# A change to a kernel

A Trainium2 kernel in Tile for eight cores. Each change is traced through the code before it is run; then its result is given, and at the end why.

## The inputs

From the reference program:

~~~python
D_MODEL = 2048
BATCH = 1
SEQ = 256
DEPTH = 1
MIX_WIDTH = D_MODEL
POOL_WIDTH = MIX_WIDTH // 2
POOL_WINDOWS = (2, 4, 8, 16)
POOL_GROUP = POOL_WIDTH // len(POOL_WINDOWS)
ATTN_WIDTH = MIX_WIDTH - POOL_WIDTH
HEAD_DIM = 128
N_HEADS = ATTN_WIDTH // HEAD_DIM
DILATED_PATTERNS = ((128, 1), (512, 4), (2048, 16))
MAX_WINDOW = max(w for w, _ in DILATED_PATTERNS)
Q_BLOCK = 128
IN_WIDTH = POOL_WIDTH + 3 * ATTN_WIDTH
D_FF = 4 * D_MODEL
NORM_EPS = 1e-6
kernel_name = "hybrid_pool_dilated_attn_block"
_drawn_inputs = setup_float32
def setup_float32(seed: int = 0) -> dict:
    key = jax.random.key(0)
    ks = jax.random.split(key, 12)
    f32 = jnp.float32
    x = jax.random.normal(ks[0], (BATCH, SEQ, D_MODEL), f32)
    norm_mix_g = 1.0 + 0.05 * jax.random.normal(ks[1], (DEPTH, D_MODEL), f32)
    w_in = jax.random.normal(ks[2], (DEPTH, D_MODEL, IN_WIDTH), f32) * D_MODEL ** -0.5
    pool_w = jax.random.normal(ks[3], (DEPTH, len(POOL_WINDOWS), POOL_GROUP, POOL_GROUP), f32) * POOL_GROUP ** -0.5
    pool_scale = 1.0 + 0.1 * jax.random.normal(ks[4], (DEPTH, POOL_WIDTH), f32)
    pool_out_norm_g = 1.0 + 0.05 * jax.random.normal(ks[5], (DEPTH, POOL_WIDTH), f32)
    attn_out_norm_g = 1.0 + 0.05 * jax.random.normal(ks[6], (DEPTH, ATTN_WIDTH), f32)
    w_out = jax.random.normal(ks[7], (DEPTH, MIX_WIDTH, D_MODEL), f32) * MIX_WIDTH ** -0.5
    norm_mlp_g = 1.0 + 0.05 * jax.random.normal(ks[8], (DEPTH, D_MODEL), f32)
    w_up = jax.random.normal(ks[9], (DEPTH, D_MODEL, D_FF), f32) * D_MODEL ** -0.5
    w_down = jax.random.normal(ks[10], (DEPTH, D_FF, D_MODEL), f32) * D_FF ** -0.5
    norm_final_g = 1.0 + 0.05 * jax.random.normal(ks[11], (D_MODEL,), f32)
    return {"x": x, "norm_mix_g": norm_mix_g, "w_in": w_in, "pool_w": pool_w,
            "pool_scale": pool_scale, "pool_out_norm_g": pool_out_norm_g,
            "attn_out_norm_g": attn_out_norm_g, "w_out": w_out, "norm_mlp_g": norm_mlp_g,
            "w_up": w_up, "w_down": w_down, "norm_final_g": norm_final_g}
def setup_float32(seed=0):
    import zlib
    import numpy as np
    out = dict(_drawn_inputs(seed))
    spreads = {}
    factors = {}
    for name, (base, spread) in spreads.items():
        noise = np.random.default_rng([zlib.crc32(name.encode()), seed]).standard_normal(out[name].shape)
        drawn = base * np.exp(spread * noise) if base else spread * noise
        out[name] = __import__('jax').numpy.asarray(drawn.astype(out[name].dtype))
    for name, factor in factors.items():
        out[name] = (out[name] * factor).astype(out[name].dtype)
    return out
def setup_inputs():
    return {k: jnp.asarray(v).astype(jnp.bfloat16) for k, v in setup_float32(0).items()}
~~~

## The kernel

This version passes the check below.

~~~python
import ml_dtypes
import numpy as np
import concourse.bass as bass
from concourse import mybir
from concourse.libnrt import CoreAddress, get_dma_mask_from_physical, logical_to_physical_core_id
G8 = [list(range(8))]
BF = mybir.dt.bfloat16
F32 = mybir.dt.float32
ALU = mybir.AluOpType
ACT = mybir.ActivationFunctionType
AX = mybir.AxisListType
EPS = 1e-6
NEG = -1.0e30
PARTNERS = (4, 5, 6, 7, 1, 2, 3, 0)
def input_shard_spec():
    X = ("core_a", "core_b", "hbm")
    H = ("hbm", "core_a", "core_b")
    return {
        "x": (None, None, "hbm"),
        "norm_mix_g": (None, "hbm"),
        "w_in": (None, "hbm", None),
        "pool_w": (None, ("core_a", "core_b"), None, "hbm"),
        "pool_scale": (None, X),
        "pool_out_norm_g": (None, X),
        "attn_out_norm_g": (None, X),
        "w_out": (None, None, H),
        "norm_mlp_g": (None, H),
        "w_up": (None, None, X),
        "w_down": (None, X, None),
        "norm_final_g": (H,),
    }
def col_block(rank):
    return 4 * (rank % 2) + rank // 2
def rank_of_block(cb):
    return 2 * (cb % 4) + cb // 4
def attention_bias():
    p = np.arange(128)[:, None]
    j = np.arange(256)[None, :]
    d = 128 + p - j
    cnt = (d <= 128).astype(np.float64) + (d % 4 == 0) + (d % 16 == 0)
    cnt = np.where(d >= 0, cnt, 0)
    ln = np.where(cnt > 0, np.log(np.maximum(cnt, 1)), NEG)
    sl = 2.0 ** -np.arange(1, 9)
    return (ln[None] - sl[:, None, None] * d[None]).astype(np.float32)
def pool_operators():
    res = np.zeros((4, 128, 384))
    s = np.arange(128)[:, None]
    for g, w in enumerate((2, 4, 8, 16)):
        t = np.arange(256)[None, :]
        e = t - s
        res[g, :, 0:256] = ((e >= 0) & (e < w)) / np.minimum(t + 1, w) - (e == 0)
        e = e[:, 0:128]
        res[g, :, 256:384] = ((e >= 0) & (e < w)) / w - (e == 0)
    return res.astype(np.float32)
def kernel(tc, ins, outs):
    nc = tc.nc
    out = outs[0]
    V, S, P, T = nc.vector, nc.scalar, nc.gpsimd, nc.tensor
    c_bias = nc.inline_tensor(attention_bias().reshape(1024, 256))
    c_pool = nc.inline_tensor(pool_operators().reshape(512, 384).astype(ml_dtypes.bfloat16))
    c_idb = nc.inline_tensor(np.eye(128, dtype=np.float32).astype(ml_dtypes.bfloat16))
    steps = []
    def at(t, f):
        steps.append((t, len(steps), f))
    def run():
        for _, _, f in sorted(steps, key=lambda e: e[:2]):
            f()
        steps.clear()
    with tc.sbuf_pool(name="c", bufs=1) as cp, tc.sbuf_pool(name="w", bufs=1) as wp, tc.sbuf_pool(
        name="t", bufs=3
    ) as tp, tc.psum_pool(name="ps", bufs=8) as pp:
        pid_s = nc.sync.partition_id()
        pid_v = nc.vector.partition_id()
        def psum():
            return pp.tile([128, 512], F32, name="ps", tag="ps")
        def psum_b():
            return pp.tile([128, 1024], BF, name="psb", tag="ps")
        chain = []
        def load(dst, src, depth=3):
            i = nc.sync.dma_start(out=dst, in_=src)
            if depth and len(chain) >= depth:
                tc.add_manual_dep(
                    i.ins,
                    chain[-depth].ins.name,
                    mybir.DependencyInfo(mybir.DependencyClass.Sync, mybir.DependencyReason.DATA),
                    reason="pace the weight stream",
                )
            chain.append(i)
        x_sb = cp.tile([128, 2, 1024], BF, name="x_sb")
        idb = cp.tile([128, 128], BF, name="idb")
        gmv = cp.tile([8, 128], BF, name="gmv")
        vec = cp.tile([5, 128], BF, name="vec")
        nc.scalar.dma_start(out=gmv[:], in_=ins["norm_mix_g"][0].rearrange("(k p) -> k p", p=128))
        nc.sync.dma_start(out=idb[:], in_=c_idb[:, :])
        for b in range(2):
            nc.sync.dma_start(out=x_sb[:, b], in_=ins["x"][0, b * 128 : b * 128 + 128, :])
        w_in = ins["w_in"][0].rearrange("(k p) c -> p k c", p=128)
        wi = {}
        for n, off in (("q", 1024), ("k", 2048), ("v", 3072), ("u", 0)):
            for c in range(2):
                wi[n, c] = wp.tile([128, 4, 256], BF, name=f"wi_{n}{c}")
                load(wi[n, c][:], w_in[:, 4 * c : 4 * c + 4, bass.ds((pid_s // 2) * 256 + off, 256)], depth=4)
        for lo, n, key in ((0, 2, "norm_mlp_g"), (2, 1, "pool_scale"), (3, 1, "pool_out_norm_g"), (4, 1, "attn_out_norm_g")):
            nc.sync.dma_start(out=vec[lo : lo + n, :], in_=ins[key][0].rearrange("(k p) -> k p", p=128))
        bias = cp.tile([128, 256], F32, name="bias")
        load(bias[:], c_bias[bass.ds(pid_s * 128, 128), :])
        at_ = cp.tile([128, 384], BF, name="at")
        load(at_[:], c_pool[bass.ds((pid_s // 2) * 128, 128), :])
        pw = cp.tile([128, 2, 128], BF, name="pw")
        load(pw[:], ins["pool_w"][0, 0].rearrange("(p k) f -> p k f", k=2))
        w_o = ins["w_out"][0].rearrange("(k p) c -> p k c", p=128)
        wo = []
        for i in range(8):
            wo.append(wp.tile([128, 2, 256], BF, name=f"wo{i}"))
            load(wo[i][:], w_o[:, 2 * i : 2 * i + 2], depth=4)
        w_up = ins["w_up"][0].rearrange("(k p) c -> p k c", p=128)
        wu = {}
        for c in range(4):
            n = 2 if c < 2 else 4
            for i in range(16 // n):
                w = wp.tile([128, n, 256], BF, name=f"wu{c}_{i}")
                load(w[:], w_up[:, n * i : n * i + n, 256 * c : 256 * c + 256], depth=4)
                for k in range(n):
                    wu[c, n * i + k] = w[:, k]
        g3 = cp.tile([128, 256], BF, name="g3")
        load(g3[:], ins["norm_final_g"][:].unsqueeze(0).to_broadcast([128, 256]))
        w_dn = ins["w_down"][0].rearrange("(k p) c -> p k c", p=128)
        wd = {}
        bits = [pid_s % 2, (pid_s // 2) % 2, pid_s // 4]
        for j, m in enumerate(PARTNERS):
            flip = [(1 - bits[i]) if m >> i & 1 else bits[i] for i in range(3)]
            for i in range(2):
                wd[j, i] = wp.tile([128, 4, 256], BF, name=f"wd{j}_{i}")
                load(wd[j, i][:], w_dn[:, 4 * i : 4 * i + 4, bass.ds(flip[0] * 1024 + flip[1] * 256 + flip[2] * 512, 256)], depth=4)
        ssx = cp.tile([128, 2], F32, name="ssx")
        ssx_r = cp.tile([128, 2], F32, name="ssx_r")
        st = [cp.tile([128, 2, 3, 128], BF, name=f"st{b}") for b in range(2)]
        st_r = [cp.tile([128, 3, 128], BF, name=f"st_r{b}") for b in range(2)]
        us = [cp.tile([128, 256], BF, name=f"us{b}") for b in range(2)]
        us_r = [cp.tile([128, 256], BF, name=f"us_r{b}") for b in range(2)]
        yA = [cp.tile([128, 128], BF, name=f"yA{b}") for b in range(2)]
        yP = [cp.tile([128, 128], BF, name=f"yP{b}") for b in range(2)]
        yA_all = [cp.tile([128, 8, 128], BF, name=f"yAa{b}") for b in range(2)]
        yP_all = [cp.tile([128, 8, 128], BF, name=f"yPa{b}") for b in range(2)]
        ssy = [cp.tile([128, 2], F32, name=f"ssy{b}") for b in range(2)]
        ssy_all = [cp.tile([128, 8, 2], F32, name=f"ssya{b}") for b in range(2)]
        x1T = [[cp.tile([128, 128], BF, name=f"x1T{b}{c}") for c in range(2)] for b in range(2)]
        x1T_all = [[cp.tile([128, 8, 128], BF, name=f"x1Ta{b}{c}") for c in range(2)] for b in range(2)]
        ss2 = [cp.tile([128, 1], F32, name=f"ss2{b}") for b in range(2)]
        ss2_all = [cp.tile([128, 8, 1], F32, name=f"ss2a{b}") for b in range(2)]
        prt_in = {(b, j): cp.tile([128, 256], BF, name=f"prti{b}_{j}") for b in range(2) for j in range(7)}
        fin = [cp.tile([128, 256], BF, name=f"fin{b}") for b in range(2)]
        fin_all = [cp.tile([128, 8, 256], BF, name=f"fina{b}") for b in range(2)]
        ss3 = [cp.tile([128, 1], F32, name=f"ss3{b}") for b in range(2)]
        ss3_all = [cp.tile([128, 8, 1], F32, name=f"ss3a{b}") for b in range(2)]
        warm = cp.tile([128, 512], BF, name="warm")
        V.memset(warm[:], 0.0)
        mh = cp.tile([128, 2], F32, name="mh")
        V.memset(mh[:], -0.5)
        for b in range(2):
            V.memset(fin_all[b][:].rearrange("p r f -> p (r f)").bitcast(F32), 0.0)
            V.memset(ss3_all[b][:], 0.0)
        ones = cp.tile([128, 1], BF, name="ones")
        V.memset(ones[:], 1.0)
        eps = cp.tile([128, 1], F32, name="eps")
        V.memset(eps[:], EPS)
        actw = cp.tile([128, 1], F32, name="actw")
        S.activation(out=actw[:], in_=mh[:, 0:1], func=ACT.Exp)
        groups = [[ssx_r], *[[t] for t in st_r], *[[t] for t in us_r]]
        for b in range(2):
            groups += [[yA_all[b]], [yP_all[b]], [ssy_all[b]], [x1T_all[b][0]], [x1T_all[b][1]], [ss2_all[b]], [fin_all[b], ss3_all[b]]]
        groups += [[t] for t in prt_in.values()]
        sem_no = {id(t): i for i, g in enumerate(groups) for t in g}
        shared = [t[:] for g in groups for t in g]
        with tc.collective(replica_groups=G8, shared_outs=shared, sems=len(groups)) as cc, tc.manual_schedule(
            engines={mybir.EngineType.PE, mybir.EngineType.Activation, mybir.EngineType.DVE, mybir.EngineType.Pool}
        ):
            def sem(t):
                return cc.sems[sem_no[id(t)]]
            def gather(dst, src, pattern="R p f -> S p R f"):
                inc = cc.remote_dma_broadcast_einops(dst[:], src[:], remote_sem=sem(dst), repeat=pattern)
                cc.wait_inc(sem(dst), 16, acquire=[dst[:]])
            def arms():
                for arm in tc.SwitchCoreId([mybir.EngineType.Pool], n=256):
                    rank = arm.logical % 8
                    base = arm.logical - rank
                    me = logical_to_physical_core_id(arm.logical, arm.node_id_4)
                    def to(r, base=base, me=me, node=arm.node_id_4):
                        ph = logical_to_physical_core_id(base + r, node)
                        a = CoreAddress.from_physical(ph)
                        return dict(pid=a.pnc, routing_id=a.rid, dma_engine_mask=get_dma_mask_from_physical(me, ph))
                    def frm(r, base=base, me=me, node=arm.node_id_4):
                        return bin(get_dma_mask_from_physical(logical_to_physical_core_id(base + r, node), me)).count("1")
                    yield rank, to, frm
            def swap(dst, src_of):
                for rank, to, frm in arms():
                    cc.remote_dma(dst[:], src_of(rank ^ 1), remote_sem=sem(dst), **to(rank ^ 1))
                    cc.wait_inc(sem(dst), frm(rank ^ 1), acquire=[dst[:]])
            D = {}
            xT = [cp.tile([128, 8, 128], BF, name=f"xT{b}") for b in range(2)]
            xres = cp.tile([128, 2, 256], BF, name="xres")
            junk = cp.tile([128, 1024], BF, name="junk")
            def warmup():
                z = psum()
                T.matmul(z[:], lhsT=warm[:, 0:128], rhs=warm[:], start=True, stop=True)
            for i in range(5):
                at(9.0 + 0.4 * i, warmup)
            def gmt():
                pv = psum_b()
                T.transpose(pv[:, 0:8], gmv[:], idb[0:8, 0:8])
                gm = cp.tile([128, 8], F32, name="gm")
                V.tensor_copy(out=gm[:], in_=pv[:, 0:8])
                D["gm"] = gm
                idf = cp.tile([128, 128], F32, name="idf")
                P.tensor_copy(out=idf[:], in_=idb[:])
                D["idf"] = idf
            at(11.3, gmt)
            def vect():
                pv = psum_b()
                T.transpose(pv[:, 0:5], vec[:], idb[0:5, 0:5])
                vecT = cp.tile([128, 5], F32, name="vecT")
                V.tensor_copy(out=vecT[:], in_=pv[:, 0:5])
                pscg = cp.tile([128, 1], F32, name="pscg")
                V.tensor_tensor(out=pscg[:], in0=vecT[:, 2:3], in1=vecT[:, 3:4], op=ALU.mult)
                D.update(g2=vecT[:, 0:2], psc=vecT[:, 2:3], aog=vecT[:, 4:5], pscg=pscg)
                V.tensor_copy(out=xres[:], in_=x_sb[:, :, bass.ds((pid_v // 2) * 256, 256)])
            at(20.3, vect)
            def xt(b, t0):
                def tr():
                    pt = psum_b()
                    for k in range(8):
                        T.transpose(pt[:, k * 128 : k * 128 + 128], x_sb[:, b, k * 128 : k * 128 + 128], idb[:])
                    for h in range(2):
                        V.tensor_tensor(
                            out=xT[b][:, 4 * h : 4 * h + 4],
                            in0=pt[:, 512 * h : 512 * h + 512].rearrange("p (k t) -> p k t", k=4),
                            in1=D["gm"][:, 4 * h : 4 * h + 4].unsqueeze(2).to_broadcast([128, 4, 128]),
                            op=ALU.mult,
                        )
                    S.activation(out=junk[:], in_=x_sb[:, b], func=ACT.Square, scale=2048.0 ** -0.5, accum_out=ssx[:, b : b + 1])
                at(t0, tr)
            xt(0, 11.4)
            xt(1, 12.2)
            at(13.6, lambda: swap(ssx_r, lambda r: ssx[:]))
            def rx_():
                rx = cp.tile([128, 2], F32, name="rx")
                V.scalar_tensor_tensor(out=rx[:], in0=ssx[:], scalar=EPS, in1=ssx_r[:], op0=ALU.add, op1=ALU.add)
                P.tensor_tensor(out=rx[:], in0=rx[:], in1=mh[:], op=ALU.pow)
                rxs = cp.tile([128, 2], F32, name="rxs")
                V.tensor_scalar(out=rxs[:], in0=rx[:], scalar1=128.0 ** -0.5, scalar2=None, op0=ALU.mult)
                D.update(rx=rx, rxs=rxs)
            def rb_():
                z = psum()
                for b in range(2):
                    T.matmul(
                        z[:, b * 128 : b * 128 + 128], lhsT=D["rx"][:, b : b + 1].to_broadcast([128, 128]), rhs=D["idf"][:], start=True, stop=True
                    )
                rb = cp.tile([128, 256], F32, name="rb")
                V.tensor_copy(out=rb[:], in_=z[:, 0:256])
                D["rb"] = rb
            at(15.3, rx_)
            at(16.7, rb_)
            def proj(n, b, t0, evict):
                key = n, b
                def mms(i):
                    def go():
                        if i == 0:
                            D[key] = psum()
                        z = D[key]
                        if n in "qk":
                            hd, k2 = i // 4, i % 4 * 2
                            for k in (k2, k2 + 1):
                                T.matmul(
                                    z[:, hd * 128 : hd * 128 + 128],
                                    lhsT=wi[n, k // 4][:, k % 4, hd * 128 : hd * 128 + 128],
                                    rhs=xT[b][:, k],
                                    start=k == 0,
                                    stop=k == 7,
                                )
                        else:
                            T.matmul(z[:, 0:256], lhsT=xT[b][:, i], rhs=wi[n, i // 4][:, i % 4], start=i == 0, stop=i == 7)
                    return go
                for i in range(8):
                    at(t0 + 0.131 * i, mms(i))
                def ev():
                    z = D[key][:, 0:256]
                    evict(z)
                at(t0 + 1.1, ev)
            def heads(z):
                return z.rearrange("p (h t) -> p h t", h=2)
            def ev_q(b):
                return lambda z: S.activation(out=st[b][:, :, 0, :], in_=heads(z), func=ACT.Copy)
            def ev_k(b):
                return lambda z: V.tensor_tensor(
                    out=st[b][:, :, 1, :],
                    in0=heads(z),
                    in1=D["rb"][:, b * 128 : b * 128 + 128].unsqueeze(1).to_broadcast([128, 2, 128]),
                    op=ALU.mult,
                )
            def ev_v(b):
                return lambda z: S.activation(out=st[b][:, :, 2, :], in_=heads(z), func=ACT.Copy, scale=D["rx"][:, b : b + 1])
            def ev_u(b):
                return lambda z: S.activation(out=us[b][:], in_=z, func=ACT.Copy, scale=D["rx"][:, b : b + 1])
            qkv = [cp.tile([128, 3, 128], BF, name=f"qkv{b}") for b in range(2)]
            u_sb = [cp.tile([128, 256], BF, name=f"u_sb{b}") for b in range(2)]
            sq = [cp.tile([128, 2, 128], BF, name=f"sq{b}") for b in range(2)]
            d_sb = [cp.tile([128, 2, 128], BF, name=f"d_sb{b}") for b in range(2)]
            def attention(i, t0):
                nj = 128 * (i + 1)
                t = {}
                def add():
                    V.tensor_tensor(
                        out=qkv[i][:].unsqueeze(1), in0=st[i][:, bass.ds(pid_v % 2, 1)], in1=st_r[i][:].unsqueeze(1), op=ALU.add
                    )
                def scores():
                    t["s"] = psum()
                    for j in range(i + 1):
                        T.matmul(t["s"][:, j * 128 : j * 128 + 128], lhsT=qkv[i][:, 0], rhs=qkv[j][:, 1], start=True, stop=True)
                def biased():
                    t["sc"] = tp.tile([128, 256], F32, name="sc")
                    V.scalar_tensor_tensor(
                        out=t["sc"][:, 0:nj], in0=t["s"][:, 0:nj], scalar=D["rxs"][:, i : i + 1], in1=bias[:, 256 - nj : 256], op0=ALU.mult, op1=ALU.add
                    )
                    t["nm"] = tp.tile([128, 1], F32, name="nm")
                    V.reduce_max(out=t["nm"][:], in_=t["sc"][:, 0:nj], axis=AX.X, negate=True)
                def expo():
                    t["pr"] = tp.tile([128, 256], BF, name="pr")
                    t["den"] = tp.tile([128, 1], F32, name="den")
                    S.activation(out=t["pr"][:, 0:nj], in_=t["sc"][:, 0:nj], func=ACT.Exp, bias=t["nm"][:], accum_out=t["den"][:])
                def norm():
                    V.reciprocal(out=t["den"][:], in_=t["den"][:])
                    V.tensor_scalar(out=t["pr"][:, 0:nj], in0=t["pr"][:, 0:nj], scalar1=t["den"][:], scalar2=None, op0=ALU.mult)
                def trans():
                    t["pt"] = psum_b()
                    for j in range(i + 1):
                        T.transpose(t["pt"][:, j * 128 : j * 128 + 128], t["pr"][:, j * 128 : j * 128 + 128], idb[:])
                def tcopy():
                    t["pT"] = tp.tile([128, 256], BF, name="pT")
                    V.tensor_copy(out=t["pT"][:, 0:nj], in_=t["pt"][:, 0:nj])
                def values():
                    t["o"] = psum()
                    for j in range(i + 1):
                        T.matmul(t["o"][:, 0:128], lhsT=qkv[j][:, 2], rhs=t["pT"][:, j * 128 : j * 128 + 128], start=j == 0, stop=j == i)
                def done():
                    V.tensor_scalar(out=yA[i][:], in0=t["o"][:, 0:128], scalar1=D["aog"], scalar2=None, op0=ALU.mult)
                    S.activation(out=sq[i][:, 1], in_=t["o"][:, 0:128], func=ACT.Square)
                for dt, f in (
                    (0, add),
                    (0.35, scores),
                    (0.55, biased),
                    (1.2, expo),
                    (1.75, norm),
                    (2.05, trans),
                    (2.3, tcopy),
                    (2.6, values),
                    (2.9, done),
                    (3.2, lambda: gather(yA_all[i], yA[i])),
                ):
                    at(t0 + dt, f)
            def pool(b, t0):
                t = {}
                def add():
                    V.tensor_tensor(out=u_sb[b][:], in0=us[b][:], in1=us_r[b][:], op=ALU.add)
                def mix():
                    t["d"] = psum()
                    for c in range(2):
                        o = t["d"][:, c * 128 : c * 128 + 128]
                        for s in range(b + 1):
                            uc = u_sb[s][:].rearrange("p (f two) -> p two f", two=2)
                            lo = 256 if s else 128 * b
                            T.matmul(o, lhsT=uc[:, c], rhs=at_[:, lo : lo + 128], start=s == 0, stop=s == b)
                def dcopy():
                    S.activation(out=d_sb[b][:].rearrange("p a b -> p (a b)"), in_=t["d"][:, 0:256], func=ACT.Copy)
                def weigh():
                    t["y"] = psum()
                    for c in range(2):
                        T.matmul(t["y"][:, 0:128], lhsT=pw[:, c], rhs=d_sb[b][:, c], start=c == 0, stop=c == 1)
                def done():
                    V.tensor_scalar(out=yP[b][:], in0=t["y"][:, 0:128], scalar1=D["pscg"][:], scalar2=None, op0=ALU.mult)
                    S.activation(out=sq[b][:, 0], in_=t["y"][:, 0:128], func=ACT.Square, scale=D["psc"])
                for dt, f in (
                    (0, add),
                    (0.3, mix),
                    (0.6, dcopy),
                    (1.0, weigh),
                    (1.3, done),
                    (1.6, lambda: gather(yP_all[b], yP[b])),
                ):
                    at(t0 + dt, f)
            def ystats(b, t0):
                def go():
                    ss_ps = psum()
                    for n in range(2):
                        T.matmul(ss_ps[:, n : n + 1], lhsT=sq[b][:, n], rhs=ones[:], start=True, stop=True)
                    V.tensor_scalar(out=ssy[b][:], in0=ss_ps[:, 0:2], scalar1=1.0 / 1024, scalar2=EPS / 8, op0=ALU.mult, op1=ALU.add)
                    gather(ssy_all[b], ssy[b])
                at(t0, go)
            def swap_qkv(b):
                return lambda: swap(st_r[b], lambda r: st[b][:, r % 2].rearrange("p a t -> p (a t)"))
            def swap_u(b):
                return lambda: swap(us_r[b], lambda r: us[b][:])
            proj("q", 0, 13.7, ev_q(0))
            proj("q", 1, 14.75, ev_q(1))
            proj("k", 0, 15.8, ev_k(0))
            proj("v", 0, 16.9, ev_v(0))
            at(18.35, swap_qkv(0))
            proj("k", 1, 17.95, ev_k(1))
            proj("u", 0, 19.0, ev_u(0))
            at(20.45, swap_u(0))
            proj("v", 1, 20.1, ev_v(1))
            at(21.6, swap_qkv(1))
            proj("u", 1, 21.2, ev_u(1))
            at(22.7, swap_u(1))
            attention(0, 19.7)
            pool(0, 21.7)
            ystats(0, 23.7)
            attention(1, 22.9)
            pool(1, 24.0)
            ystats(1, 26.4)
            x1 = [cp.tile([128, 256], F32, name=f"x1_{b}") for b in range(2)]
            def out_proj(b, tA, tP):
                t = {}
                def ry_():
                    ry_s = cp.tile([128, 2], F32, name=f"ry_s{b}")
                    V.reduce_sum(out=ry_s[:], in_=ssy_all[b][:].rearrange("p r f -> p f r"), axis=AX.X)
                    P.tensor_tensor(out=ry_s[:], in0=ry_s[:], in1=mh[:], op=ALU.pow)
                    t["ry"] = ry_s
                def mms(n):
                    def go():
                        if "o" not in t:
                            t["o"] = psum()
                        for k in range(8):
                            kk = n * 8 + k
                            T.matmul(
                                t["o"][:, n * 256 : n * 256 + 256],
                                lhsT=(yP_all, yA_all)[n][b][:, k],
                                rhs=wo[kk // 2][:, kk % 2],
                                start=k == 0,
                                stop=k == 7,
                            )
                    return go
                def first():
                    n, src = (1, t["o"][:, 256:512]) if tA < tP else (0, t["o"][:, 0:256])
                    t["t"] = tp.tile([128, 256], F32, name="x1t")
                    V.scalar_tensor_tensor(out=t["t"][:], in0=src, scalar=t["ry"][:, n : n + 1], in1=xres[:, b], op0=ALU.mult, op1=ALU.add)
                def second():
                    n, src = (0, t["o"][:, 0:256]) if tA < tP else (1, t["o"][:, 256:512])
                    x1b = tp.tile([128, 256], BF, name="x1b")
                    V.scalar_tensor_tensor(out=x1b[:], in0=src, scalar=t["ry"][:, n : n + 1], in1=t["t"][:], op0=ALU.mult, op1=ALU.add)
                    pt = psum_b()
                    for c in range(2):
                        T.transpose(pt[:, c * 128 : c * 128 + 128], x1b[:, c * 128 : c * 128 + 128], idb[:])
                    V.tensor_scalar(out=x1T[b][0][:], in0=pt[:, 0:128], scalar1=D["g2"][:, 0:1], scalar2=None, op0=ALU.mult)
                    gather(x1T_all[b][0], x1T[b][0])
                    S.activation(out=x1T[b][1][:], in_=pt[:, 128:256], func=ACT.Copy, scale=D["g2"][:, 1:2])
                    gather(x1T_all[b][1], x1T[b][1])
                    V.scalar_tensor_tensor(out=x1[b][:], in0=src, scalar=t["ry"][:, n : n + 1], in1=t["t"][:], op0=ALU.mult, op1=ALU.add)
                    junk2 = tp.tile([128, 256], BF, name="junk2")
                    S.activation(out=junk2[:], in_=x1[b][:], func=ACT.Square, scale=2048.0 ** -0.5, accum_out=ss2[b][:])
                    gather(ss2_all[b], ss2[b])
                tm = max(tA, tP)
                at(min(tA, tP) + 0.1, ry_)
                at(tA, mms(1))
                at(tP, mms(0))
                at(tm + 0.9, first)
                at(tm + 1.2, second)
            out_proj(0, 24.7, 25.3)
            out_proj(1, 28.6, 28.4)
            aT = [[cp.tile([128, 128], BF, name=f"aT{b}_{f}") for f in range(8)] for b in range(2)]
            zu = {}
            def up_half(b, f, c):
                def go():
                    if c == 0:
                        zu[b, f] = psum()
                    z = zu[b, f]
                    for cb in range(8):
                        k = 2 * cb + c
                        T.matmul(
                            z[:, 0:128],
                            lhsT=wu[f // 2, k][:, (f % 2) * 128 : (f % 2) * 128 + 128],
                            rhs=x1T_all[b][c][:, rank_of_block(cb)],
                            start=c == 0 and cb == 0,
                            stop=c == 1 and cb == 7,
                        )
                    if c == 1:
                        rl = tp.tile([128, 128], BF, name="rl")
                        S.activation(out=rl[:], in_=z[:, 0:128], func=ACT.Relu)
                        V.tensor_tensor(out=aT[b][f][:], in0=rl[:], in1=rl[:], op=ALU.mult)
                return go
            t0 = 30.5
            for b, c in ((0, 0), (0, 1), (1, 0), (1, 1), (0, 2), (1, 2), (0, 3), (1, 3)):
                for h in range(2):
                    for f in (2 * c, 2 * c + 1):
                        at(t0, up_half(b, f, h))
                        t0 += 0.53
            r2 = []
            def r2_():
                for b in range(2):
                    r = cp.tile([128, 1], F32, name=f"r2{b}")
                    V.reduce_sum(out=r[:], in_=ss2_all[b][:].rearrange("p r f -> p (r f)"), axis=AX.X)
                    V.tensor_scalar(out=r[:], in0=r[:], scalar1=EPS, scalar2=None, op0=ALU.add)
                    V.reciprocal(out=r[:], in_=r[:])
                    r2.append(r)
            at(t0, r2_)
            at(t0, lambda: S.activation(out=actw[:], in_=eps[:], func=ACT.Sqrt))
            own = {}
            def down(b, j):
                def go():
                    if j == 7:
                        z = own[b]
                    else:
                        z = psum()
                    for k in range(8):
                        T.matmul(z[:, 0:256], lhsT=aT[b][k][:], rhs=wd[j, k // 4][:, k % 4], start=j < 7 and k == 0, stop=j < 7 and k == 7)
                    if j < 7:
                        pr_sb = tp.tile([128, 256], BF, name="prt")
                        if j % 2:
                            S.activation(out=pr_sb[:], in_=z[:, 0:256], func=ACT.Copy)
                        else:
                            V.tensor_copy(out=pr_sb[:], in_=z[:, 0:256])
                        dst = prt_in[b, j]
                        for rank, to, frm in arms():
                            cc.remote_dma(dst[:], pr_sb[:], remote_sem=sem(dst), **to(rank ^ PARTNERS[j]))
                            cc.wait_inc(sem(dst), frm(rank ^ PARTNERS[j]), acquire=[dst[:]])
                return go
            def red(b, j):
                def go():
                    if j == 0:
                        own[b] = psum()
                    T.matmul(own[b][:, 0:256], lhsT=idb[:], rhs=prt_in[b, j][:], start=j == 0, stop=j == 6)
                return go
            def finish(b):
                def go():
                    x2 = tp.tile([128, 256], F32, name="x2")
                    V.scalar_tensor_tensor(out=x2[:], in0=own[b][:, 0:256], scalar=r2[b][:], in1=x1[b][:], op0=ALU.mult, op1=ALU.add)
                    junk2 = tp.tile([128, 256], BF, name="junk2")
                    S.activation(out=junk2[:], in_=x2[:], func=ACT.Square, scale=2048.0 ** -0.5, accum_out=ss3[b][:])
                    V.tensor_tensor(out=fin[b][:], in0=x2[:], in1=g3[:], op=ALU.mult)
                    for rank, to, frm in arms():
                        cc.remote_dma(fin_all[b][:, rank], fin[b][:], remote_sem=sem(fin_all[b]), **to(0))
                        cc.remote_dma(ss3_all[b][:, rank], ss3[b][:], remote_sem=sem(fin_all[b]), **to(0))
                        if rank == 0:
                            cc.wait_inc(sem(fin_all[b]), 2 * sum(frm(r) for r in range(8)), acquire=[fin_all[b][:], ss3_all[b][:]])
                return go
            def store(b):
                def go():
                    s3 = tp.tile([128, 1], F32, name="s3")
                    V.reduce_sum(out=s3[:], in_=ss3_all[b][:].rearrange("p r f -> p (r f)"), axis=AX.X)
                    r3 = tp.tile([128, 1], F32, name="r3")
                    S.activation(out=r3[:], in_=s3[:], func=ACT.Sqrt, bias=eps[:])
                    V.reciprocal(out=r3[:], in_=r3[:])
                    for hf in range(2):
                        ob = tp.tile([128, 4, 256], BF, name="ob")
                        src = fin_all[b][:].rearrange("p (q two) f -> p q two f", two=2)[:, :, hf]
                        V.tensor_scalar(out=ob[:], in0=src, scalar1=r3[:], scalar2=None, op0=ALU.mult)
                        eng = nc.scalar if hf else nc.sync
                        eng.dma_start(
                            out=out[0, b * 128 : b * 128 + 128, hf * 1024 : hf * 1024 + 1024], in_=ob[:].rearrange("p q f -> p (q f)")
                        )
                return go
            for j in range(7):
                at(t0 + 1.05 * j, down(0, j))
            for j in range(7):
                at(t0 + 7.4 + 1.18 * j, down(1, j))
                at(t0 + 7.4 + 1.18 * j + 1.1, red(0, j) if j < 5 else lambda: None)
            t1 = t0 + 7.4 + 1.18 * 6
            at(t1 - 0.01, red(0, 5))
            at(t1 - 0.008, down(0, 7))
            at(t1 - 0.006, red(0, 6))
            at(t1 - 0.004, finish(0))
            for j in range(6):
                at(t1 + 1.2 + 0.13 * j, red(1, j))
            at(t1 + 2.0, down(1, 7))
            at(t1 + 3.0, red(1, 6))
            at(t1 + 3.1, finish(1))
            at(t1 + 3.2, store(0))
            at(t1 + 3.3, store(1))
            run()
~~~

## The check

Each version is built for the chip and then run in the instruction-level simulator with its race detector on. The run must end, and the outputs must be finite and agree with the reference within bounds. A version can fail by a data race, a semaphore race, a deadlock, NaN or inf, wrong values, a read of memory that it has not written, or a refusal by the build. The simulator fills memory that was never written with NaN and refuses most reads of bytes that still belong to an earlier tile. Tile gives a tile its slot at its first write; tiles of one tag take their slots in the order in which the code first writes them, while other ready work may be reordered; a deadlock over slots is found when the kernel is built. The race detector takes semaphore waits and drains, with what follows from them, as order. Queue order serves between TensorE's matmuls and transposes, except in the row-tile case below; on another engine it does not order a compute instruction's write after an earlier compute instruction's read, whatever the distance. It also counts as data races, when nothing orders them, two engines on one PSUM bank and 32-partition quadrant, reads included; two matmuls from different row tiles of one tiling mode into one bank and quadrant; and two Pool instructions in which different Q7 cores both read or both write the same 16 partitions, the cores being counted from each operand's start partition. A wait on an engine's compute instruction covers its earlier compute instructions. Most reads of SBUF or PSUM bytes last written under another tensor's name are refused, padding included.

## Change 1, to the kernel above

~~~diff
--- before.py
+++ after.py
@@ -90,8 +90,8 @@
         idb = cp.tile([128, 128], BF, name="idb")
         gmv = cp.tile([8, 128], BF, name="gmv")
         vec = cp.tile([5, 128], BF, name="vec")
+        nc.scalar.dma_start(out=idb[:], in_=c_idb[:, :])
         nc.scalar.dma_start(out=gmv[:], in_=ins["norm_mix_g"][0].rearrange("(k p) -> k p", p=128))
-        nc.sync.dma_start(out=idb[:], in_=c_idb[:, :])
         for b in range(2):
             nc.sync.dma_start(out=x_sb[:, b], in_=ins["x"][0, b * 128 : b * 128 + 128, :])
         w_in = ins["w_in"][0].rearrange("(k p) c -> p k c", p=128)
@@ -172,23 +172,29 @@
         groups += [[t] for t in prt_in.values()]
         sem_no = {id(t): i for i, g in enumerate(groups) for t in g}
         shared = [t[:] for g in groups for t in g]
-        with tc.collective(replica_groups=G8, shared_outs=shared, sems=len(groups)) as cc, tc.manual_schedule(
+        with tc.collective(replica_groups=G8, shared_outs=shared, sems=len(groups) + 1) as cc, tc.manual_schedule(
             engines={mybir.EngineType.PE, mybir.EngineType.Activation, mybir.EngineType.DVE, mybir.EngineType.Pool}
         ):
+            sent = cc.sems[len(groups)]
+            n_sent = [0] * 8
             def sem(t):
                 return cc.sems[sem_no[id(t)]]
             def gather(dst, src, pattern="R p f -> S p R f"):
-                inc = cc.remote_dma_broadcast_einops(dst[:], src[:], remote_sem=sem(dst), repeat=pattern)
+                cc.remote_dma_broadcast_einops(dst[:], src[:], remote_sem=sem(dst), repeat=pattern, local_sem=sent)
+                for r in range(8):
+                    n_sent[r] += nc.gpsimd.remote_dma_broadcast_local_sem_inc
                 cc.wait_inc(sem(dst), 16, acquire=[dst[:]])
             def arms():
                 for arm in tc.SwitchCoreId([mybir.EngineType.Pool], n=256):
                     rank = arm.logical % 8
                     base = arm.logical - rank
                     me = logical_to_physical_core_id(arm.logical, arm.node_id_4)
-                    def to(r, base=base, me=me, node=arm.node_id_4):
+                    def to(r, base=base, me=me, rank=rank, node=arm.node_id_4):
                         ph = logical_to_physical_core_id(base + r, node)
                         a = CoreAddress.from_physical(ph)
-                        return dict(pid=a.pnc, routing_id=a.rid, dma_engine_mask=get_dma_mask_from_physical(me, ph))
+                        mask = get_dma_mask_from_physical(me, ph)
+                        n_sent[rank] += bin(mask).count("1")
+                        return dict(pid=a.pnc, routing_id=a.rid, dma_engine_mask=mask, local_sem=sent)
                     def frm(r, base=base, me=me, node=arm.node_id_4):
                         return bin(get_dma_mask_from_physical(logical_to_physical_core_id(base + r, node), me)).count("1")
                     yield rank, to, frm
@@ -214,7 +220,7 @@
                 idf = cp.tile([128, 128], F32, name="idf")
                 P.tensor_copy(out=idf[:], in_=idb[:])
                 D["idf"] = idf
-            at(11.3, gmt)
+            at(11.7, gmt)
             def vect():
                 pv = psum_b()
                 T.transpose(pv[:, 0:5], vec[:], idb[0:5, 0:5])
@@ -226,10 +232,13 @@
                 V.tensor_copy(out=xres[:], in_=x_sb[:, :, bass.ds((pid_v // 2) * 256, 256)])
             at(20.3, vect)
             def xt(b, t0):
+                t = {}
                 def tr():
-                    pt = psum_b()
+                    t["pt"] = psum_b()
                     for k in range(8):
-                        T.transpose(pt[:, k * 128 : k * 128 + 128], x_sb[:, b, k * 128 : k * 128 + 128], idb[:])
+                        T.transpose(t["pt"][:, k * 128 : k * 128 + 128], x_sb[:, b, k * 128 : k * 128 + 128], idb[:])
+                def ev():
+                    pt = t["pt"]
                     for h in range(2):
                         V.tensor_tensor(
                             out=xT[b][:, 4 * h : 4 * h + 4],
@@ -239,9 +248,10 @@
                         )
                     S.activation(out=junk[:], in_=x_sb[:, b], func=ACT.Square, scale=2048.0 ** -0.5, accum_out=ssx[:, b : b + 1])
                 at(t0, tr)
-            xt(0, 11.4)
-            xt(1, 12.2)
-            at(13.6, lambda: swap(ssx_r, lambda r: ssx[:]))
+                at(t0 + 0.8, ev)
+            xt(0, 11.6)
+            xt(1, 12.5)
+            at(14.0, lambda: swap(ssx_r, lambda r: ssx[:]))
             def rx_():
                 rx = cp.tile([128, 2], F32, name="rx")
                 V.scalar_tensor_tensor(out=rx[:], in0=ssx[:], scalar=EPS, in1=ssx_r[:], op0=ALU.add, op1=ALU.add)
@@ -258,8 +268,8 @@
                 rb = cp.tile([128, 256], F32, name="rb")
                 V.tensor_copy(out=rb[:], in_=z[:, 0:256])
                 D["rb"] = rb
-            at(15.3, rx_)
-            at(16.7, rb_)
+            at(15.7, rx_)
+            at(17.65, rb_)
             def proj(n, b, t0, evict):
                 key = n, b
                 def mms(i):
@@ -399,24 +409,24 @@
                 return lambda: swap(st_r[b], lambda r: st[b][:, r % 2].rearrange("p a t -> p (a t)"))
             def swap_u(b):
                 return lambda: swap(us_r[b], lambda r: us[b][:])
-            proj("q", 0, 13.7, ev_q(0))
-            proj("q", 1, 14.75, ev_q(1))
-            proj("k", 0, 15.8, ev_k(0))
-            proj("v", 0, 16.9, ev_v(0))
-            at(18.35, swap_qkv(0))
-            proj("k", 1, 17.95, ev_k(1))
-            proj("u", 0, 19.0, ev_u(0))
-            at(20.45, swap_u(0))
-            proj("v", 1, 20.1, ev_v(1))
-            at(21.6, swap_qkv(1))
-            proj("u", 1, 21.2, ev_u(1))
-            at(22.7, swap_u(1))
-            attention(0, 19.7)
-            pool(0, 21.7)
-            ystats(0, 23.7)
-            attention(1, 22.9)
-            pool(1, 24.0)
-            ystats(1, 26.4)
+            proj("q", 0, 14.5, ev_q(0))
+            proj("q", 1, 15.55, ev_q(1))
+            proj("k", 0, 16.6, ev_k(0))
+            proj("v", 0, 17.9, ev_v(0))
+            at(19.4, swap_qkv(0))
+            proj("k", 1, 18.95, ev_k(1))
+            proj("u", 0, 20.0, ev_u(0))
+            at(21.5, swap_u(0))
+            proj("v", 1, 21.05, ev_v(1))
+            at(22.6, swap_qkv(1))
+            proj("u", 1, 22.1, ev_u(1))
+            at(23.6, swap_u(1))
+            attention(0, 21.3)
+            pool(0, 23.3)
+            ystats(0, 25.4)
+            attention(1, 24.3)
+            pool(1, 25.3)
+            ystats(1, 27.8)
             x1 = [cp.tile([128, 256], F32, name=f"x1_{b}") for b in range(2)]
             def out_proj(b, tA, tP):
                 t = {}
@@ -464,8 +474,8 @@
                 at(tP, mms(0))
                 at(tm + 0.9, first)
                 at(tm + 1.2, second)
-            out_proj(0, 24.7, 25.3)
-            out_proj(1, 28.6, 28.4)
+            out_proj(0, 26.8, 27.3)
+            out_proj(1, 30.0, 29.4)
             aT = [[cp.tile([128, 128], BF, name=f"aT{b}_{f}") for f in range(8)] for b in range(2)]
             zu = {}
             def up_half(b, f, c):
@@ -487,7 +497,7 @@
                         S.activation(out=rl[:], in_=z[:, 0:128], func=ACT.Relu)
                         V.tensor_tensor(out=aT[b][f][:], in0=rl[:], in1=rl[:], op=ALU.mult)
                 return go
-            t0 = 30.5
+            t0 = 31.5
             for b, c in ((0, 0), (0, 1), (1, 0), (1, 1), (0, 2), (1, 2), (0, 3), (1, 3)):
                 for h in range(2):
                     for f in (2 * c, 2 * c + 1):
@@ -513,7 +523,7 @@
                     for k in range(8):
                         T.matmul(z[:, 0:256], lhsT=aT[b][k][:], rhs=wd[j, k // 4][:, k % 4], start=j < 7 and k == 0, stop=j < 7 and k == 7)
                     if j < 7:
-                        pr_sb = tp.tile([128, 256], BF, name="prt")
+                        pr_sb = cp.tile([128, 256], BF, name=f"prt{b}_{j}")
                         if j % 2:
                             S.activation(out=pr_sb[:], in_=z[:, 0:256], func=ACT.Copy)
                         else:
@@ -575,4 +585,8 @@
             at(t1 + 3.1, finish(1))
             at(t1 + 3.2, store(0))
             at(t1 + 3.3, store(1))
+            def drain():
+                for rank, to, frm in arms():
+                    cc.wait_inc(sent, n_sent[rank], acquire_for_writing=[fin[1][:]], block_collective=True)
+            at(t1 + 3.15, drain)
             run()
~~~

### Trace

1. Hunks, in order.
   - The `idb` load moves from the sync queue to the scalar queue, ahead of `gmv`.
   - The collective takes `len(groups) + 1` semaphores. `sent` is the last, and `n_sent` holds eight Python counters.
   - `gather` passes `local_sem=sent` and adds `remote_dma_broadcast_local_sem_inc` to all eight counters.
   - `to` adds the popcount of the mask to `n_sent[rank]` and passes `local_sem=sent`.
   - `gmt` moves to 11.7.
   - `xt` splits into `tr` and `ev`, joined by `t["pt"]`.
   - The ssx swap, `rx_`, `rb_`, projections, swaps, `attention`, `pool`, `ystats`, `out_proj` and `t0` get new times.
   - `pr_sb` leaves the three-slot tag `prt` for 14 tiles `prt{b}_{j}` in `cp`.
   - `drain`, at t1+3.15, waits on `sent`.

2. `idb` load. The first reader is a PE transpose in `tr` at 11.6, and `gmt` reads it later. The load is traced before both, so Tile sees the read after write and supplies the wait. `gmv` and `idb` have separate destinations, so their order on the queue is immaterial.

3. Semaphore indices. `groups` holds 1+2+2 = 5, then 7 per b = 14, then 14 for `prt_in`: 33 in all. `sem(t)` gives 0..32 and `sent` is 33 of 34. No receive wait shares it.

4. Does `ev` use `D["gm"]` before it exists? Sorted order is `tr(0)` 11.6, `gmt` 11.7, `ev(0)` 12.4, `tr(1)` 12.5, `ev(1)` 13.3. The line `D["gm"] = gm` runs at 11.7, before 12.4. Each call of `xt` has its own `t`, so the two `pt` do not mix. `ssx` columns 0 and 1 are written at 12.4 and 13.3, and the swap at 14.0 reads both.

5. First PSUM slots. Warmups take five, then `pt0`, `pv` and `pt1` take three, which makes eight. `q0` at 14.5 takes the first warmup's slot, whose only user is one matmul. `q1`, `k0`, `rb` and `v0` take the other warmup slots, and `k1` at 18.95 takes `pv`, read out at 11.7. The transposes write all of `pt` before the DVE reads it, and the tracked dependency keeps PE and DVE apart on that bank.

6. Names in the projection stage.
   - `rx_` at 15.7 follows the swap at 14.0 and makes `D["rx"]` and `D["rxs"]`.
   - `rb_` at 17.65 reads `D["rx"]` and `D["idf"]` (11.7).
   - `k0` evicts at 16.6+1.1 = 17.7 and reads `D["rb"]`, which is 0.05 earlier. The order is decided in Python, so the small margin suffices.
   - `v0` evicts at 19.0. `st[0]` has q at 15.6, k at 17.7 and v at 19.0, and its swap is at 19.4.
   - `u0` evicts at 21.1, swap 21.5.
   - `st[1]` has q at 16.65, k at 20.05 and v at 22.15, swap 22.6.
   - `u1` evicts at 23.2, swap 23.6.

   Every sent source is written first.

7. Attention and pool.
   - `attention(0)` adds at 21.3, after 19.4, and is done at 24.2 with `D["aog"]` from 20.3.
   - `pool(0)` adds at 23.3, after 21.5, and is done at 24.6.
   - `ystats(0)` at 25.4 finds both halves of `sq[0]`.
   - `attention(1)` adds at 24.3, after 22.6, and is done at 27.2.
   - `pool(1)` adds at 25.3, after 23.6, and is done at 26.6.
   - `ystats(1)` at 27.8 finds both.

8. `out_proj(0, 26.8, 27.3)`: `yA_all[0]` is gathered at 24.5, `yP_all[0]` at 24.9, and `ssy_all[0]` at 25.4 before `ry_` at 26.9. `first` is at 28.2 and `second` at 28.5. `out_proj(1, 30.0, 29.4)`: `yP_all[1]` comes at 26.9, `yA_all[1]` at 27.5, and `ry_` at 29.5. Here tA < tP is false, so `first` at 30.9 takes columns 0:256 and `second` at 31.2 takes 256:512. Both column groups share a bank, and the PSUM page says a start clears the written bits of the whole bank. But `mms(0)` finishes its eight matmuls before `mms(1)` starts, and data is not cleared, so the finished sums stay.

9. MLP. `up_half` starts at 31.5, after the gathers at 28.5 and 31.2. Blocks (0,0) and (0,1) take eight trips, so b=1 begins at 31.5+8·0.53 = 35.74. Two `zu` are open at a time. Later times hang on `t0` and keep their relative order, `own[b]` included.

10. Are the source buffers safe now that completion goes to `sent`? Previously `prt` turned over three slots, and the fourth `pr_sb` would overwrite a tile under a send. Now 14 names are each written once. `ssx`, `st`, `us`, `yA`, `yP`, `ssy`, `x1T`, `ss2`, `fin` and `ss3` are also not rewritten after a send. Growth is 14·512 − 3·512 = 5632 bytes. The weights take 16+8+32+32 = 88 KiB, and the rest is roughly 70 KiB, far under the 208 KiB that the Trainium skill's SBUF page gives.

11. Does `drain` ask for the right total? Sends per core through `to`: swaps 5, partial sums 14, final sends 4, which is 23, each adding the popcount of its mask. There are 12 gathers (yA, yP, ssy, two x1T and ss2, per b). All are traced before t1+3.15, since `finish(1)` is at t1+3.1, and `n_sent[rank]` is read when `drain` is traced. Each `to(...)` is evaluated once per send, and `frm` adds nothing.

12. Could one rank be counted by several arms? `rank = arm.logical % 8` and `base = arm.logical - rank` allow for logical ids above 7. If the loop visited 256 arms, rank 0 would be counted 32 times and the wait could not be met: a hang. The argument `n=256` may instead be a size of the switch, with the arms being the group's eight cores. `SwitchCoreId`'s body is not printed and the Trainium skill does not say. This suspicion stays open. The printed lines do not establish a hang.

13. Is the shared `sent` a semaphore race? There is one wait, for the total of all increments, in the printed code, and no send follows it. A partial set cannot satisfy it, so the DMA page's warning about in-flight DMAs filling one count for another does not bite. Local completions need no step of a peer after the drain, and each receive wait precedes it on Pool on every core alike. Rank 0's final wait is traced before its drain, and its peers' sends also precede their drains.

14. `acquire_for_writing=[fin[1][:]]` names a tile last read by the sends. Nothing rewrites it, so the acquisition adds no conflict. The stores run on DVE, Activation and the sync and scalar queues, and read `fin_all` acquired in `finish`.

15. Weighing. No race, unwritten read or slot cycle was found. The riskiest new access is the wait on `sent`, closed by `n_sent[rank] += bin(mask).count("1")` beside each send, provided that one arm exists per rank. The remaining risk is a hang from overcounting. The forecast is a pass.

Verdict before the run: it passes the check (chance of passing: 71 in 100).

### Result

The version deadlocked.

~~~text
concourse.bass_interp.DeadlockException: Deadlock detected!
 Core 5 deadlocked waiting for Sem97 (barrier_Pool_Activation_PE_DVE_SP_release), sem=0 is_ge 1 in instruction I-19613
 Core 5 deadlocked waiting for Sem134 (collective_33_88), sem=464 is_ge 8896 in instruction I-13643
~~~

## Trying a fix

Step 12 suspected this overcount but left it open. On core 5, collective_33_88 is `sent`: with 12 gathers at 16 and 272 from `to`, 464 arrive, while 192 + 32·272 = 8896 is awaited, because 32 arms share `n_sent[rank]`. Each traced arm needs its own total.

~~~diff
--- before.py
+++ after.py
@@ -177,22 +177,22 @@
         ):
             sent = cc.sems[len(groups)]
-            n_sent = [0] * 8
+            n_sent = [0] * 256
             def sem(t):
                 return cc.sems[sem_no[id(t)]]
             def gather(dst, src, pattern="R p f -> S p R f"):
                 cc.remote_dma_broadcast_einops(dst[:], src[:], remote_sem=sem(dst), repeat=pattern, local_sem=sent)
-                for r in range(8):
+                for r in range(256):
                     n_sent[r] += nc.gpsimd.remote_dma_broadcast_local_sem_inc
                 cc.wait_inc(sem(dst), 16, acquire=[dst[:]])
             def arms():
-                for arm in tc.SwitchCoreId([mybir.EngineType.Pool], n=256):
+                for i, arm in enumerate(tc.SwitchCoreId([mybir.EngineType.Pool], n=256)):
                     rank = arm.logical % 8
                     base = arm.logical - rank
                     me = logical_to_physical_core_id(arm.logical, arm.node_id_4)
-                    def to(r, base=base, me=me, rank=rank, node=arm.node_id_4):
+                    def to(r, base=base, me=me, i=i, node=arm.node_id_4):
                         ph = logical_to_physical_core_id(base + r, node)
                         a = CoreAddress.from_physical(ph)
                         mask = get_dma_mask_from_physical(me, ph)
-                        n_sent[rank] += bin(mask).count("1")
+                        n_sent[i] += bin(mask).count("1")
                         return dict(pid=a.pnc, routing_id=a.rid, dma_engine_mask=mask, local_sem=sent)
                     def frm(r, base=base, me=me, node=arm.node_id_4):
@@ -587,6 +587,6 @@
             at(t1 + 3.3, store(1))
             def drain():
-                for rank, to, frm in arms():
-                    cc.wait_inc(sent, n_sent[rank], acquire_for_writing=[fin[1][:]], block_collective=True)
+                for i, (rank, to, frm) in enumerate(arms()):
+                    cc.wait_inc(sent, n_sent[i], acquire_for_writing=[fin[1][:]], block_collective=True)
             at(t1 + 3.15, drain)
             run()
~~~

Each of the 256 arms now adds only its own masks and the 12 gathers, so the arm that core 5 runs should ask for 192 + 272 = 464, the value already reached. No tile, time or space changes. The risks are an arm order that differs between visits, unequal totals padded at the join, and a fault in the stores or the end of the kernel that the deadlock hid. These look small. Chance of passing: 84 in 100.

The patched version passed the check.

The run confirms that a total per traced arm ends the deadlock; it was simulated, not run on a chip. The patch cures the fault and keeps the blocking drain, giving up nothing of the change. The cause states 16 per gather and 272 as facts, but they are inferred from the message on equal mask sums over the 32 arms. No printed place repeats the slip. The moved `idb` load and new times were never tested alone.

## Why change 1 failed

A loop over `tc.SwitchCoreId` traces every arm's body, while a core executes only its own, so a Python total that the bodies add to and that a core's wait must match may take from them only what that core's own arm adds; keeping it per arm does that. The rule follows from the code and the run. Before the change no total was carried across sends: each gather's receive wait took the constant 16, and every other receive wait took `frm` inside its own arm. The Trainium skill's page on debugging hangs lists unsatisfiable semaphore waits as a cause, so a chip would be expected to hang too (not run).

The trace in hindsight. Step 12 raised the real cause, then left it open as "do not establish a hang", and step 15 forecast a pass "provided that one arm exists per rank". The printed code weighs against that: `n=256` together with `arm.logical % 8`, `base = arm.logical - rank` and `arm.node_id_4` serves ids beyond one group of eight. With eight arms of ids 0 to 7 the modulo and `base` would have nothing to do.

Step 11's "evaluated once per send" is false: `to(...)` is evaluated once per arm for each send in tracing. Its 23 sends and 12 gathers are right as what one core executes.

Step 13 is wrong that each receive wait precedes the drain on Pool. A default `cc.wait_inc` executes nothing and holds no engine; only the drain, with `block_collective=True`, is a Pool wait. Its "There is one wait, for the total of all increments" also assumed the total that step 12 left open.

Step 10's claim that previously "the fourth `pr_sb` would overwrite a tile under a send" does not fit the first kernel, which passed with the three-slot tag and the race detector on. Its "roughly 70 KiB" is too low: the tiles of `cp` and the three slots per tag of `tp` come to about 97 KiB, so the total is about 185 KiB, still below 208 KiB.

To carry over. When a change accumulates a semaphore total in Python inside a per-core switch, count how many traced arms add to each entry and compare that with the increments one core executes.
